# A change to a kernel

A Trainium2 kernel in raw Bass. Each change is traced through the code before it is run; then its result is given, and at the end why.

## The inputs

From the reference program:

~~~python
D_MODEL = 2048
BATCH = 1
SEQ = 512
DEPTH = 2
GRID_W = 64
CTX_LEN = 256
D_MIX = D_MODEL
D_CONV = D_MIX // 4
D_ATTN = D_MIX // 2
D_POOL = D_MIX // 4
N_HEADS = 8
V_DIM = D_ATTN // N_HEADS
QK_DIM = V_DIM // 2
ATTN_SCALE = QK_DIM ** -0.5
Q_BLOCK = 128
CONV_W = 3
POOL_WINDOWS = (2, 4, 8, 16)
N_POOL_GROUPS = 4
POOL_GROUP = D_POOL // N_POOL_GROUPS
ROPE_THETA = 10000.0
LN_EPS = 1e-5
RMS_EPS = 1e-5
DEEPNORM_ALPHA = (2 * DEPTH) ** 0.25
DEEPNORM_BETA = (8 * DEPTH) ** -0.25
SPLIT_SIZES = (D_CONV, D_CONV, D_CONV, D_CONV, D_ATTN, D_ATTN, D_ATTN, D_ATTN, D_POOL, D_POOL)
SPLIT_POINTS = tuple(int(s) for s in np.cumsum(SPLIT_SIZES)[:-1])
D_IN = sum(SPLIT_SIZES)
ATT_K_OFF = 4 * D_CONV + D_ATTN
ATT_V_END = 4 * D_CONV + 3 * D_ATTN
DEPTH_2 = 1
D_MIX_2 = D_MODEL
HEAD_DIM = 64
D_ATTN_2 = D_MIX_2 // 2
D_CONV_2 = D_MIX_2 - D_ATTN_2
N_Q_HEADS = D_ATTN_2 // HEAD_DIM
N_KV_HEADS = 4
GQA_GROUP = N_Q_HEADS // N_KV_HEADS
D_KV = N_KV_HEADS * HEAD_DIM
def setup_inputs(seed=0):
    out = dict(first_inputs(seed))
    for name, value in second_inputs(seed + 1).items():
        if name != "x":
            out[name + "_2"] = value
    return out
def setup_inputs(seed=0):
    import zlib
    import numpy as np
    out = dict(_drawn_inputs(seed))
    spreads = {}
    factors = {'ctx': 4.619,
     'b_mod': 6.473,
     'lam_q1': 8.0,
     'lam_k1': 8.0,
     'lam_q2': 8.0,
     'lam_k2': 8.0,
     'subln_g': 52.34,
     'pool_scale': 58.128,
     'sinks_2': 21.111,
     'rel_bias_2': 3.016}
    for name, (base, spread) in spreads.items():
        noise = np.random.default_rng([zlib.crc32(name.encode()), seed]).standard_normal(out[name].shape)
        drawn = base * np.exp(spread * noise) if base else spread * noise
        out[name] = __import__('jax').numpy.asarray(drawn.astype(out[name].dtype))
    for name, factor in factors.items():
        out[name] = (out[name] * factor).astype(out[name].dtype)
    return out
~~~

## The kernel

This version passes the check below. Parts that the changes do not touch are left out, as marked.

~~~python
import math
from contextlib import ExitStack
import numpy as np
import concourse.bass as bass
from concourse import mybir
F32 = mybir.dt.float32
F32R = mybir.dt.float32r
BF16 = mybir.dt.bfloat16
ALU = mybir.AluOpType
ACT = mybir.ActivationFunctionType
AX_X = mybir.AxisListType.X
P = 128
D = 2048
KT = D // P
SEQ, CTX = 512, 256
# ... lines 16 to 47 left out
TILE0 = {}
_at = 0
for _n, _i, _t in STREAM:
    TILE0[_n] = _at
# ... lines 52 to 68 left out
class At:
    def __init__(self, c, k=0, i=0):
        if isinstance(i, int):
            c, k, i = c + k * i, 0, 0
        self.c, self.k, self.i = c, k, i
    def __add__(self, n):
        return At(self.c + n, self.k, self.i)
    def __sub__(self, n):
        return self + -n
    @property
    def odd(self):
        assert self.k % 2 == 0
        return self.c % 2
    @property
    def half(self):
        assert self.k % 2 == 0
        return At(self.c // 2, self.k // 2, self.i)
    def times(self, n):
        return At(self.c * n, self.k * n, self.i)
    @property
    def val(self):
        return self.i * self.k + self.c if self.k else self.c
def build(nc, A, out):
    with ExitStack() as ctx:
# ... lines 93 to 97 left out
        def sem(name, credit=0):
            s = ctx.enter_context(nc.semaphore(name))
            credits[id(s)] = credit
            return s
# ... lines 102 to 108 left out
        xy = sb("xy", KT * SEQ)
# ... lines 110 to 122 left out
        t1 = sb("t1", SEQ)
        t2 = sb("t2", SEQ)
# ... lines 125 to 137 left out
        S = psum("S", 2048)
        pv = psum("pv", 512)
# ... lines 140 to 146 left out
        mod0_sums = [S[:, MC * n:MC * (n + 1)] for n in range(2)]
        mod0_cols = (misc, pv)
        whole = (evt, ev[3])
        whole_early = (evt, t2)
        c_rows = ((gates[:, 2048:2048 + D // 2], crow[:, :]),
                  (c_ctx_row[:, 0:D // 2], c_ctx_row[:, D // 2:D]),
                  (gates[:, 2048:2048 + D // 2], crow[:, :]))
        product = vtok[:, 768:1024].bitcast(BF16)
        xy3 = xy[:, :].rearrange("p (k t) -> p k t", t=SEQ)
        maps = [work[:, (SEQ + CTX) * m:(SEQ + CTX) * (m + 1)] for m in range(2)]
        a_t = work[:, 1536:1536 + 6 * SEQ]
# ... lines 158 to 163 stand in the diff
        k_ctx = dram("k_ctx", (DEPTH, N_HEADS, P, CTX))
        v_ctx = dram("v_ctx", (DEPTH, N_HEADS, P, CTX))
        c1_d = dram("c1_d", (P, KT, CTX))
        x1_d = dram("x1_d", (P, KT, SEQ))
# ... lines 168 to 189 left out
        stat_done = sem("stat_done")
        dev_ready = sem("dev_ready")
# ... lines 192 to 238 left out
        ln_sd = sem("ln_sd")
        n_ready = sem("n_ready")
# ... lines 241 to 252 left out
        th_done = sem("th_done")
        ypw_done = sem("ypw_done", 2)
        pool_done = sem("pool_done", 1)
# ... lines 256 to 261 stand in the diff
            return n.val
        def grant(eng, *sems):
            for s in sems:
                eng.sem_inc(s, credits[id(s)])
# ... lines 266 to 281 left out
        def early_x(k):
            return tile(xy, k, SEQ)
        def tile(t, k, T):
            return t[:, bass.ds(k * SEQ, T)]
# ... lines 286 to 292 left out
        def part(c, k, T=SEQ):
            return xy[:, bass.ds(k * CTX + KT * CTX, CTX)] if c == "c" else tile(xy, k, T)
# ... lines 295 to 298 left out
        def loop(eng, first, last, body):
            with eng.Fori(first, last) as i:
                body(i)
# ... lines 302 to 308 left out
        LN_AT = {"c": 0, "a": 16, "b": 32, "cln": 48, "g": 56}
        D_AT = {"c": 0, "cln": 16}
        SQ_AT = {"c": 0, "cln": 1}
        ST_NO = {"a": 0, "b": 1, "g": 2}
# ... lines 313 to 318 left out
        def j_at(phase, i, p=0):
            t = {n: t for n, _, t in STREAM}[phase]
            return At(TILE0[phase] + p, t, i)
        def a_at(phase, i, p=0):
# ... lines 323 to 325 left out
        def chunk_at(phase, i, p=0):
# ... lines 327 to 329 left out
        def _(sp):
            def load(j, src):
                sp.wait_ge(lo_done, shown(lo_done, (j - 1).times(2)))
                sp.dma_start(raw[:, j.odd * D:(j.odd + 1) * D], src).then_inc(raw_landed[j.odd], 16)
# ... lines 334 to 343 left out
            for e in range(M0_STEPS):
# ... lines 345 to 350 left out
                sp.dma_start(xy[:, s * D:(s + 1) * D], A["wm0"][e:e + 1]).then_inc(m0_landed[s], 16)
# ... lines 352 to 372 left out
        def _(pool):
            def mods(phase, i, tiles=range(MOD_TILES), per=MOD_TILES):
                sets, col = MOD_OF[phase]
                first = (3 * D // MC * MOD_LAYER[sets[0]] + col // MOD_COLS - 2 * D // MC) * MOD_TILES
                for t in tiles:
                    m = At(CHUNK0[phase] * MOD_TILES + t, per, i)
                    pool.wait_ge(mod_used, shown(mod_used, m - 1))
                    pool.sem_inc(pool_step, 1)
# ... lines 381 to 385 left out
            def head_step(c):
                def load_v(i, waits=True):
                    l = PASS[c] - 1
                    if waits:
                        pool.wait_ge(pv_done, shown(pv_done, At(8 * PASS[c], 1, i)))
                        pool.sem_inc(pool_step, 1)
                    pool.dma_start(vtok[:, SEQ:SEQ + CTX], v_ctx[l][bass.ds(i, 1)]).then_inc(v_ld, 16)
                def step(i, attn=True, attn2=True):
                    if c == "c":
                        mods("chead", i, range(MOD_TILES // 4), MOD_TILES // 4)
                    else:
                        mods(c + "head", i, range(2))
                        if attn:
                            pool.wait_ge(qk_ready, shown(qk_ready, At(8 * PASS[c], 1, i)))
                            pool.sem_inc(pool_step, 1)
                        pool.dma_start(k_raw, k_ctx[PASS[c] - 1][bass.ds(i, 1)]).then_inc(k_ld, 16)
                        mods(c + "head", i, range(2, MOD_TILES))
                    if c == "c":
                        pool.wait_ge(qk_ready, shown(qk_ready, At(1, 1, i)))
                        pool.sem_inc(pool_step, 1)
                        pool.dma_start(k_ctx[0][bass.ds(i, 1)], kb[:, 0:CTX]).then_inc(k_st, 16)
                        pool.wait_ge(vt_evac, shown(vt_evac, At(1, 1, i)))
                        pool.sem_inc(pool_step, 1)
# ... lines 409 to 429 left out
            def residual(c, phase, x):
                T = TOK.get(c, SEQ)
                def body(i):
                    for p in range(4):
# ... lines 434 to 438 left out
                        pool.sem_inc(pool_step, 1)
# ... lines 440 to 450 left out
                else:
                    loop(pool, 0, 4, body)
            def store(c, dst, count):
# ... lines 454 to 459 stand in the diff
                             (ev[3][0:32, 0:16], A["rel_bias"]), (ev[3][0:32, 16:400], A["onehot"]),
                             (bias_row[:], A["negmask"])):
                pool.dma_start(dst, src).then_inc(consts, 16)
            for dst, src in ((edge[:], A["edge"]),
                             (work[:, 0:KT * CTX].rearrange("p (k t) -> p k t", t=CTX), A["ctxT"])):
                pool.dma_start(dst, src).then_inc(late_consts, 16)
# ... lines 466 to 495 left out
            def kv1_store(i):
                pool.wait_ge(acc_free, shown(acc_free, a_at("kv1", i, 1) + 1))
                pool.sem_inc(pool_step, 1)
                pool.dma_start(k_ctx[1][bass.ds(i, 1)], kb[:, 0:CTX]).then_inc(k_st, 16)
                pool.wait_ge(vt_evac, shown(vt_evac, At(VT0["kv1"] + 1, 1, i)))
                pool.sem_inc(pool_step, 1)
# ... lines 502 to 507 left out
            pool.wait_ge(x_st, shown(x_st, 32))
            pool.wait_ge(dve_phase, shown(dve_phase, after("bconv")))
            c_row(2)
            head_step("b")
# ... lines 512 to 517 stand in the diff
                pool.wait_ge(b_used, shown(b_used, At(0, 1, i)))
                pool.sem_inc(pool_step, 1)
                for e in range(2):
                    rows = bass.AP(bias_d.tensor, i * (2 * P * 384) + (e * P * 384 + BLOCK - 1), [[383, P], [1, 256]])
# ... lines 522 to 531 left out
        def _(act):
            def f(out, in_, func=ACT.Copy, **kw):
                return nc.scalar.activation(out, in_, func, **kw)
            def hi(j, halves=(0, 1)):
                if 0 in halves:
                    act.wait_ge(raw_landed[j.odd], shown(raw_landed[j.odd], j.half.times(16) + 16))
                for h in halves:
                    used = (half_done, tile_done)[h]
                    act.wait_ge(used, shown(used, j - 1))
                    s = slice(j.odd * D + h * D // 2, j.odd * D + (h + 1) * D // 2)
                    f(w_hi[:, s], raw[:, s]).then_inc(hi_done, 1)
            def hi_next(j, p, first):
                if not first or p > 1:
                    hi(j + 1)
                elif p == 0:
                    hi(j + 2)
            def modulate_pair(c, src, T, scale, bias, i, normed=None, to=whole):
                for s in range(2):
                    k = i * 2 + s
                    if normed is not None:
                        act.wait_ge(n_ready, shown(n_ready, At(normed + s + 1, 2, i)))
                    if s == 0 or normed is not None:
# ... lines 554 to 561 stand in the diff
                        f(tile(h_hi, i * 4 + s, T), part(c, i * 4 + s, T)).then_inc(hhi_done, 1)
                loop(act, first // 4, last // 4, body)
            def half_and_tanh(x, half, th):
                f(half, x, ACT.Copy, scale=0.5)
                return f(th, x, ACT.Tanh, scale=0.5)
            def conv(c):
                T, phase = TOK[c], c + "conv"
                def body(g, ctx_norm=None, first=False):
                    for p in range(4):
# ... lines 571 to 584 left out
                        if ctx_norm == 1 and p == 3:
                            norm_affine("c", CTX, 0)
# ... lines 587 to 594 left out
            def heads(c):
# ... lines 596 to 598 left out
                def inverse_root(i):
                    act.wait_ge(y_done, shown(y_done, At(h0 - 2, 1, i)))
                    act.wait_ge(ms_done, shown(ms_done, At(h0 - 1, 1, i)))
                    f(t2[:, 0:T], misc[:, 0:T], ACT.Ln, scale=1.0 / P, bias=eps[:, 0:1]).then_inc(var_ready, 1)
                    act.drain()
                    f(t2[:, 0:T], t2[:, 0:T], ACT.Exp, scale=-0.5).then_inc(sd_done, 1)
                def exps(i, p):
# ... lines 606 to 608 left out
                    for m in range(2):
                        e = f(maps[m][:, 0:NK], S[:, 1024 * m:1024 * m + NK], ACT.Exp,
                              bias=small[:, m:m + 1], accum_out=small[:, 2 + m:3 + m])
                    e.then_inc(exp_done, 1)
                def projected(i, p):
# ... lines 614 to 622 left out
                    if p == 0:
                        f(ev[0][:, 0:T], x, scale=QK ** -0.5).then_inc(acc_free, 1)
# ... lines 625 to 628 left out
                def attention_evac(i, p):
# ... lines 630 to 632 left out
                    f(a_t[:, 0:NK // P * T].rearrange("p (k t) -> p k t", t=T)[:, :, P * p:P * (p + 1)],
                      S[:, 0:NK].rearrange("p (k q) -> p k q", q=P)).then_inc(at_evac, 1)
# ... lines 635 to 637 left out
                def squared(i, osq):
                    act.wait_ge(pv_done, shown(pv_done, At(h0, 1, i)))
                    f(osq[:, 0:T], pv[:, 0:T], ACT.Square).then_inc(osq_done, 1)
# ... lines 641 to 708 left out
            def pooling(c):
                for t in range(4, 8):
                    hi(j_at(c + "pool", 0, t) + 1)
# ... lines 712 to 722 left out
            def project_out(c, phase, which):
                T = TOK.get(c, SEQ)
                def body(i):
                    for p in range(4):
                        j, a = j_at(phase, i, p), a_at(phase, i, p)
                        hi(j + 1)
                        act.wait_ge(r_done, shown(r_done, At(R_AT[c] + p - 3, 4, i)))
                        act.wait_ge(tile_done, shown(tile_done, j + 1))
                        f(ev[p][:, 0:T], acc[a.odd][:, 0:T], scale=mod(which, 2, i * 4 + p)).then_inc(acc_free, 1)
                        for n in early_pairs(c, i, p):
                            act.wait_ge(early_x_land, shown(early_x_land, 8 * KT))
                            modulate_pair("a.h", early_x, SEQ, *by_set(0), n, to=whole_early)
                def deviation_squares(i):
                    for p in range(4):
                        j, a, k = j_at(phase, i, p), a_at(phase, i, p), 4 * (i - 2) + p
                        ends_a = phase == "aout" and 4 * i + p == KT - 1
                        if phase != "out2" or 4 * i + p < KT - 1:
                            hi(j + 1)
# ... lines 741 to 746 stand in the diff
                            hi(j + 2, (0,))
                            for n in range(2):
                                modulate_pair("kv1", ctx_tile, CTX, *by_set(3), n, to=whole_early)
                        act.wait_ge(acc_free, shown(acc_free, a + 1))
                        act.wait_ge(ssq_added, shown(ssq_added, 16 * ST_NO[c] + 2 * k - 2))
                        f(ev[(2 * k + 1) % 4][:], part(c, 8 + k), ACT.Square).then_inc(ssq_ready, 1)
# ... lines 753 to 756 left out
                    body(3)
                else:
                    loop(act, 0, 2, body)
# ... lines 760 to 770 stand in the diff
                for n in range(4):
                    act.wait_ge(d_ready, shown(d_ready, At(D_AT[c] + n + 1, 4, g)))
                    f(to[n][:, 0:T], part(c, base + g * 4 + n, T), ACT.Square).then_inc(sq_ready, 1)
            def deviation(c, T, count):
                _, var, bank, _ = norm_buffers(c)
                act.wait_ge(sq_used, shown(sq_used, SQ_AT[c] + 1))
                f(var[:, 0:T], bank[:, 0:T], ACT.Ln, scale=1.0 / (count * P), bias=eps[:, 0:1])
                act.drain()
                f(var[:, 0:T], var[:, 0:T], ACT.Exp, scale=-0.5).then_inc(ln_sd, 1)
            def norm_affine(c, T, layer, first=0, last=KT):
                def body(i):
                    act.wait_ge(n_ready, shown(n_ready, At(LN_AT[c] + 1, 1, i)))
                    f(part(c, i, T), part(c, i, T), ACT.Identity, scale=vec(f"ln_g{layer}", i),
                      bias=vec(f"ln_b{layer}", i)).then_inc(x_ready, 1)
                loop(act, first, last, body)
            grant(act, acc_free, exp_done, at_evac, var_ready, vt_evac, t2_evac)
            act.wait_ge(vecs_land, shown(vecs_land, 16))
            f(t1[:, 0:48], vec("c0", 0, 48), ACT.Tanh, scale=0.5).then_inc(setup_act, 1)
            act.wait_ge(setup_dve, shown(setup_dve, 2))
            f(small[:, 4:8], small[:, 0:4], ACT.Exp).then_inc(setup_act, 1)
            act.wait_ge(m0_used, shown(m0_used, KT))
            f(ev[0][:], mod0_sums[0]).then_inc(m0_row, 1)
            hi(At(0))
# ... lines 794 to 797 left out
            hi(At(1))
            modulate("c.h", ctx_tile, CTX, *by_set(1))
            for c, layer, l in (("c", 0, 0), ("a", 0, 0), ("b", 2, 1)):
                T = TOK[c]
                which = {"c": 1, "a": 0, "b": 2}[c]
                if c == "a":
                    act.wait_ge(x_land, shown(x_land, 8 * KT))
                    hi(At(TILE0["aconv"] + 1))
                    act.wait_ge(tile_done, shown(tile_done, TILE0["aconv"]))
                    act.wait_ge(r_done, shown(r_done, 16))
                    modulate("a.h", late_x, SEQ, *by_set(0), KT // 2, KT)
                if c == "b":
                    hi(At(TILE0["bconv"] + 1))
                    act.wait_ge(tile_done, shown(tile_done, TILE0["bconv"]))
# ... lines 812 to 815 left out
                if c != "c":
                    act.wait_ge(dve_phase, shown(dve_phase, after(c + "head")))
                    act.wait_ge(tile_done, shown(tile_done, TILE0[c + "out"]))
# ... lines 819 to 822 left out
                if c == "a":
                    hi(At(TILE0["kv1"] + 1), (1,))
                    for n in range(2, KT // 2):
                        modulate_pair("kv1", ctx_tile, CTX, *by_set(3), n, to=whole_early)
                    def kv1(i, first=False, early=False):
                        for p in range(2):
                            j, a = j_at("kv1", i, p), a_at("kv1", i, p)
                            hi_next(j, p, first)
                            if early:
                                modulate_pair("b.h", early_x, SEQ, *by_set(2), 2 * (i - 5) + p)
# ... lines 833 to 842 left out
                    def kv1_norm(i):
                        kv1(i)
                        norm_affine("a", SEQ, 0, i * 4 - 4, i * 4)
                    kv1(0, first=True)
                    act.wait_ge(dve_phase, shown(dve_phase, after("aout")))
                    inverse_deviation("a")
                    for i in range(1, 5):
                        kv1_norm(i)
                    act.drain()
                    for i in range(5, 7):
# ... lines 853 to 870 stand in the diff
                        act.wait_ge(gs_done, shown(gs_done, At(ch, 2, i)))
                    act.wait_ge(tile_done, shown(tile_done, j + 1))
                    x = acc[a.odd][:, :]
                    if q == 0:
                        f(ev[0][:], x, scale=0.5).then_inc(acc_free, 1)
                    elif q == 1:
# ... lines 877 to 882 stand in the diff
                act.wait_ge(vt_done, shown(vt_done, VT0["kv2"] + v + 1))
                f(vtok[:, :].rearrange("p (b n) -> p b n", b=4)[:, :, P * v:P * (v + 1)],
                  misc[:, :].rearrange("p (b n) -> p b n", b=4)).then_inc(vt_evac, 1)
            for p in range(4):
                j, a = j_at("kv2", 0, p), a_at("kv2", 0, p)
                hi(j + 1)
# ... lines 889 to 894 left out
            def conv_silu(i):
                us = [tile(xy, i * 2 + (6 + s), SEQ) for s in range(2)]
                for s in range(2):
                    act.wait_ge(n_ready, shown(n_ready, At(LN_AT["cln"] + s - 1, 2, i)))
                    act.wait_ge(u2_ready, shown(u2_ready, At(s - 3, 2, i)))
                    f(us[s], us[s], ACT.Identity, scale=vec("cln_g", i * 2 + (s - 2)), bias=vec("cln_b", i * 2 + (s - 2)))
# ... lines 901 to 908 left out
            def pw_input(k):
                act.wait_ge(half_done, shown(half_done, j_at("attn2", 7, 1) + 1))
                f(tile(h_hi, 8 + k, SEQ), tile(xy, 8 + k, SEQ)).then_inc(hhi_done, 1)
            def attn2(i, proj=True, attn=True, silu=False, gate=True):
                for p in range(2):
# ... lines 914 to 916 left out
                    if not attn and p == 0:
                        value_columns(1)
                        act.wait_ge(conv_done, shown(conv_done, CONV0["glu"] + 8))
# ... lines 920 to 923 left out
                    if attn and p == 0:
                        for e in range(2):
# ... lines 926 to 931 left out
                            f(small[:, o + 8:o + 12], small[:, o:o + 4], ACT.Exp,
                              bias=sink[:, bass.ds(i * 2 + (e - 2), 1)]).then_inc(e2_done, 1)
# ... lines 934 to 936 left out
                    if attn and p == 1:
                        for e in range(2):
                            act.wait_ge(t2_done, shown(t2_done, At(e - 1, 2, i)))
                            f(s2[e][:, P:1024], S[:, 1024 * e + P:1024 * (e + 1)]).then_inc(t2_evac, 1)
                    if silu and p == 1:
                        conv_silu(i)
                    if proj and p == 0:
                        act.wait_ge(tile_done, shown(tile_done, j + 1))
                        f(qb[:], acc[a.odd][:, :], scale=QK ** -0.5).then_inc(acc_free, 1)
# ... lines 946 to 956 left out
            def pw(i):
                for t in range(2):
                    j = j_at("pw", i, t)
                    hi(j + 1)
                    for s in range(2):
# ... lines 962 to 969 left out
                        f(ev[s][:], acc[a.odd][:, :], ACT.Identity,
                          bias=vec("b_pw", i * 4 + m)).then_inc(acc_free, 1)
                for s in range(4):
                    f(tile(h_hi, i * 4 + s, SEQ), tile(xy, i * 4 + s, SEQ)).then_inc(hhi_done, 1)
            loop(act, 0, 2, pw)
            act.wait_ge(dve_phase, shown(dve_phase, after("pw")))
            act.wait_ge(tile_done, shown(tile_done, TILE0["out2"]))
# ... lines 977 to 981 left out
        def _(pe):
# ... lines 983 to 1031 left out
            def mod0_step(e, slot):
                n, k = e // KT, e % KT
                pe.wait_ge(m0_landed[slot], shown(m0_landed[slot], 16 * (e // M0_SLOTS + 1)))
                to = mod0_sums[n]
# ... lines 1036 to 1204 left out
            def deviation_sums(c):
                pe.wait_ge(dsum_ready, shown(dsum_ready, ST_NO[c] + 1))
                mm(stats[0], ones[:], t1[:], start=True, stop=True).then_inc(stat_done, 1)
                pe.wait_ge(ssum_ready, shown(ssum_ready, ST_NO[c] + 1))
                mm(stats[1], ones[:], ssq, start=True, stop=True).then_inc(stat_done, 1)
            def mean(c, T):
                pe.wait_ge(rsum_ready, shown(rsum_ready, LN_NO[c] + 1))
                mm(pv[:, 0:T], ones[:], t1[:, 0:T], start=True, stop=True).then_inc(mean_done, 1)
# ... lines 1213 to 1250 left out
            def glu(i, first=False):
# ... lines 1252 to 1254 left out
                    weight_tile(j_at("glu", i, p), a_at("glu", i, p), SEQ, h2)
# ... lines 1256 to 1341 left out
        def _(dve):
            tt, ts, stt = nc.vector.tensor_tensor, nc.vector.tensor_scalar, nc.vector.scalar_tensor_tensor
            phases_done = [0]
            def phase_done(name):
                dve.drain()
                dve.sem_inc(dve_phase, 1)
                assert DVE_PHASES[phases_done[0]] == name, name
                phases_done[0] += 1
            def lo(j, halves=(0, 1)):
                for h in halves:
                    dve.wait_ge(hi_done, shown(hi_done, j.times(2) + (h + 1)))
                    s = slice(j.odd * D + h * D // 2, j.odd * D + (h + 1) * D // 2)
                    tt(w_lo[:, s], raw[:, s], w_hi[:, s].bitcast(F32), ALU.subtract).then_inc(lo_done, 1)
# ... lines 1355 to 1359 left out
            def modulated(c, T, i, to=whole):
                for s in range(2):
                    dve.wait_ge(hhi_done, shown(hhi_done, At(H_AT[c] + s + 1, 2, i)))
                    tt(inputs(c, h_lo, i * 2 + s), to[s][:, 0:T], inputs(c, h_hi, i * 2 + s).bitcast(F32),
                       ALU.subtract).then_inc(hlo_done, 1)
            def modulate_pair(c, src, T, scale, bias, i, to=whole):
                dve.drain()
                k = i * 2 + 1
                ts(to[1][:, 0:T], src(k), scale(k), bias(k), ALU.mult, ALU.add)
                dve.drain()
                modulated(c, T, i, to)
            def modulate(c, src, T, scale, bias, first=0, last=KT):
                loop(dve, first // 2, last // 2, lambda i: modulate_pair(c, src, T, scale, bias, i))
            def split_y(c, T, first=0, last=KT):
                loop(dve, first // 4, last // 4, lambda i: split_four(c, T, i))
            def split_four(c, T, i):
                for s in range(4):
                    k = i * 4 + s
                    dve.wait_ge(hhi_done, shown(hhi_done, At(H_AT[c] + s + 1, 4, i)))
                    tt(tile(h_lo, k, T), part(c[0], k, T), tile(h_hi, k, T).bitcast(F32),
                       ALU.subtract).then_inc(hlo_done, 1)
            def mod_tiles(phase, i, tiles):
                sets, _ = MOD_OF[phase]
                for t in tiles:
# ... lines 1384 to 1390 left out
                    def add(v, q, n, to):
# ... lines 1392 to 1427 left out
            def conv(c, l):
# ... lines 1429 to 1434 left out
                def body(i, ctx_norm=None, first=False):
                    for p in range(4):
# ... lines 1437 to 1443 left out
                        if ctx_norm == 1 and p == 0:
                            add_squares("c", CTX, 3)
                            dve.drain()
                            dve.sem_inc(sqsum_ready, 1)
# ... lines 1448 to 1482 left out
            def heads(c, l):
# ... lines 1484 to 1489 left out
                def head_norm(i):
# ... lines 1491 to 1494 left out
                    stt(y, t2[:, 0:T], vec(f"subln{l}"), y, ALU.mult, ALU.mult).then_inc(y_done, 1)
# ... lines 1496 to 1499 left out
                def difference(i, p):
# ... lines 1501 to 1507 left out
                    stt(maps[0][:, 0:NK], maps[0][:, 0:NK], small[:, 4:5], maps[1][:, 0:NK],
                        ALU.mult, ALU.add).then_inc(a_ready, 1)
                def gated(i):
                    dve.wait_ge(acc_free, shown(acc_free, a_at(phase, i, 3) + 1))
                    stt(part(c, i + 4, T), evt[:, 0:T], 1.0, ev[3][:, 0:T], ALU.add, ALU.mult).then_inc(gate_used, 1)
# ... lines 1513 to 1605 left out
            def box_difference(c, g):
# ... lines 1607 to 1613 left out
                src, n, dst = 0, 1, 1
                while n < w:
# ... lines 1616 to 1618 left out
                    src, n, dst = dst, 2 * n, (2 if dst == 1 else 1)
# ... lines 1620 to 1629 left out
                dve.sem_inc(box_ready, 1)
# ... lines 1631 to 1641 left out
            def ctx_pooling(l):
                def split(ks):
                    for k in ks:
                        dve.wait_ge(hhi_done, shown(hhi_done, H_AT["c.y"] + k + 1))
                        tt(inputs("c.y", h_lo, k), part("c", k, CTX), inputs("c.y", h_hi, k).bitcast(F32),
                           ALU.subtract).then_inc(hlo_done, 1)
# ... lines 1648 to 1667 left out
            def project_out(c, phase, alpha, which=None):
# ... lines 1669 to 1671 left out
                def body(i):
                    for p in range(4):
# ... lines 1674 to 1681 left out
                        stt(r, (qb, kb)[p % 2][:, 0:T], alpha, ev[p][:, 0:T], ALU.mult, ALU.add)
                        dve.drain()
                        tt(t1[:, 0:T], t1[:, 0:T], r, ALU.add).then_inc(r_done, 1)
                        for n in early_pairs(c, i, p):
                            dve.wait_ge(early_x_land, shown(early_x_land, 8 * KT))
                            modulate_pair("a.h", early_x, SEQ, *by_set(0), n, to=whole_early)
                def add_square(n):
                    dve.drain()
                    dve.wait_ge(ssq_ready, shown(ssq_ready, 16 * ST_NO[c] + n + 1))
                    tt(ssq, ssq, ev[n % 4][:], ALU.add).then_inc(ssq_added, 1)
                def shifted(i):
                    for p in range(4):
                        j, a, k = j_at(phase, i, p), a_at(phase, i, p), 4 * (i - 2) + p
                        if phase != "out2" or 4 * i + p < KT - 1:
                            lo(j + 1)
# ... lines 1697 to 1700 left out
                        if k == 0:
                            dve.wait_ge(mean_done, shown(mean_done, LN_NO[c] + 1))
                            ts(t2[:], pv[:, :], 2.0 / D, None, ALU.mult)
                            nc.vector.memset(t1[:], 0.0)
                            nc.vector.memset(ssq, 0.0)
                            dve.drain()
                        old, new, x = part(c, k), part(c, 8 + k), (qb, kb)[p % 2][:, 0:SEQ]
                        tt(old, old, t2[:], ALU.subtract).then_inc(old_ready, 1)
                        dve.wait_ge(xin_land[p % 2], shown(xin_land[p % 2], (R_AT[c] // 2 + 2 * i + p // 2 + 1) * 16))
                        stt(x, x, alpha, t2[:], ALU.mult, ALU.subtract)
# ... lines 1711 to 1716 stand in the diff
                            for n in range(2):
                                modulate_pair("kv1", ctx_tile, CTX, *by_set(3), n, to=whole_early)
                        dve.wait_ge(tile_done, shown(tile_done, j + 1))
                        stt(new, acc[a.odd][:, :], mod(which, 2, 8 + k), x, ALU.mult, ALU.add).then_inc(acc_free, 1)
                        dve.drain()
                        tt(t1[:], t1[:], new, ALU.add).then_inc(r_done, 1)
                if c == "c":
# ... lines 1724 to 1726 left out
                    dve.sem_inc(rsum_ready, 1)
                else:
                    loop(dve, 0, 2, body)
                    dve.drain()
                    dve.sem_inc(rsum_ready, 1)
# ... lines 1732 to 1734 left out
                    dve.sem_inc(dsum_ready, 1)
                    if c == "a":
                        lo(At(TILE0["kv1"] + 1), (1,))
                    add_square(15)
                    dve.drain()
                    dve.sem_inc(ssum_ready, 1)
                phase_done(phase)
            def finish_stats(c):
                dve.wait_ge(stat_done, shown(stat_done, 2 * ST_NO[c] + 1))
                ts(t1[:], stats[0], 1.0 / D, None, ALU.mult)
                dve.drain()
                tt(t2[:], t1[:], t1[:], ALU.mult)
                dve.drain()
                dve.wait_ge(stat_done, shown(stat_done, 2 * ST_NO[c] + 2))
                stt(t2[:], stats[1], 1.0 / D, t2[:], ALU.mult, ALU.subtract).then_inc(dev_ready, 1)
            def less_rest(k, n):
# ... lines 1751 to 1760 stand in the diff
                ts(mean[:, 0:T], pv[:, 0:T], 1.0 / (count * P), None, ALU.mult)
                dve.drain()
            def centre(c, T, g, base=0):
                for n in range(4):
                    x = part(c, base + g * 4 + n, T)
                    tt(x, x, norm_buffers(c)[0][:, 0:T], ALU.subtract).then_inc(d_ready, 1)
            def add_squares(c, T, g):
                _, var, _, squares = norm_buffers(c)
                for n in range(4):
                    dve.drain()
                    dve.wait_ge(sq_ready, shown(sq_ready, At(D_AT[c] + n + 1, 4, g)))
                    tt(var[:, 0:T], var[:, 0:T], squares[n][:, 0:T], ALU.add).then_inc(sq_added, 1)
            def normalise(c, T, base, count, i=0):
                var = norm_buffers(c)[1]
                dve.wait_ge(ln_sd, shown(ln_sd, LN_NO[c] + 1))
                def scale(i, N):
                    for n in range(N):
                        x = part(c, i * N + (base + n), T)
                        tt(x, x, var[:, 0:T], ALU.mult).then_inc(n_ready, 1)
                if count <= 4:
                    scale(i, count)
                else:
                    loop(dve, 0, count // 4, lambda i: scale(i, 4))
# ... lines 1784 to 1786 left out
            grant(dve, lo_done, hlo_done, sq_added, ssq_added, mod_used, conv_done, qk_ready, gate_used, y_done, r_done, b_used,
# ... lines 1788 to 1790 left out
            stt(t2[:, 0:48], t1[:, 0:48], 1.0, vec("c0", 0, 48), ALU.add, ALU.mult)
            dve.drain()
            ts(csil[:], t2[:, 0:48], 0.5, None, ALU.mult)
# ... lines 1794 to 1796 left out
            dve.sem_inc(setup_dve, 1)
# ... lines 1798 to 1808 left out
            nc.vector.tensor_reduce(small[:, 0:4], t1p, AX_X, ALU.add).then_inc(setup_dve, 1)
# ... lines 1810 to 1821 left out
            tt(bias_row[:], bias_row[:], acc[0][0:16, 0:384], ALU.add).then_inc(setup_dve, 1)
# ... lines 1823 to 1830 left out
            for c, l in (("c", 0), ("a", 0), ("b", 1)):
# ... lines 1832 to 1850 left out
                if c == "a":
                    for n in range(2, KT // 2):
                        modulate_pair("kv1", ctx_tile, CTX, *by_set(3), n, to=whole_early)
                    def kv1(i, first=False, early=False):
                        for p in range(2):
                            lo_next(j_at("kv1", i, p), p, first)
                            if early:
                                modulate_pair("b.h", early_x, SEQ, *by_set(2), 2 * (i - 5) + p)
                    def kv1_norm(i):
                        lo(j_at("kv1", i, 0) + 1)
                        less_rest(i * 4 - 4, 4)
                        lo(j_at("kv1", i, 1) + 1)
                        dve.drain()
                        if isinstance(i, int) and i == 1:
                            dve.wait_ge(ln_sd, shown(ln_sd, LN_NO["a"] + 1))
                        scaled(i * 4 - 4, 4)
                    kv1(0, first=True)
                    finish_stats("a")
                    kv1_norm(1)
                    loop(dve, 2, 5, kv1_norm)
                    dve.wait_ge(x_ready, shown(x_ready, 32))
                    for i in range(5, 7):
                        kv1(i, early=True)
# ... lines 1874 to 1894 stand in the diff
            dve.drain()
            TAP_PARTS = (range(0, 10), range(10, 20), range(20, TAPS))
            def taps(c, part, between=None):
                u = tile(xy, c + 8, SEQ)
                for tap in TAP_PARTS[part]:
# ... lines 1900 to 1905 left out
                    if tap == 0:
                        ts(u, x, w, vec("dw_b", c), ALU.mult, ALU.add)
                    elif tap == 1:
                        ts(t2[:], x, w, None, ALU.mult)
                    else:
                        o = t2[:] if tap % 2 else u
                        stt(o, x, w, o, ALU.mult, ALU.add)
                if part == 2:
                    dve.drain()
                    tt(u, u, t2[:], ALU.add)
                    dve.drain()
                    tt(t1[:], t1[:], u, ALU.add)
                    dve.drain()
            def glu(i, first=False):
                for ch in range(2):
                    for q in range(3):
                        lo_next(j_at("glu", i, 3 * ch + q), 3 * ch + q, first)
# ... lines 1923 to 1926 left out
                    dve.wait_ge(acc_free, shown(acc_free, a_at("glu", i, 3 * ch + 1) + 1))
                    stt(work[:, TAPS - 1:TAPS - 1 + SEQ], evt[:], 1.0, ev[0][:], ALU.add, ALU.mult).then_inc(conv_done, 1)
                    dve.drain()
                    dve.wait_ge(acc_free, shown(acc_free, a_at("glu", i, 3 * ch + 2) + 1))
                    stt(gates[:, bass.ds(i * 1024 + 512 * ch, SEQ)], ev[3][:], 1.0, ev[2][:],
                        ALU.add, ALU.mult).then_inc(gs_done, 1)
# ... lines 1933 to 1937 left out
            dve.sem_inc(rsum_ready, 1)
            def cln_squares():
# ... lines 1940 to 1946 left out
                dve.sem_inc(sqsum_ready, 1)
                dve.wait_ge(vt_evac, shown(vt_evac, VT0["kv2"] + 2))
                phase_done("kv2")
            def conv_silu(i):
                for s in range(2):
                    dve.wait_ge(th_done, shown(th_done, At(s - 1, 2, i)))
                    u = tile(xy, i * 2 + (6 + s), SEQ)
                    stt(u, ev[2 * s][:], 1.0, u, ALU.add, ALU.mult).then_inc(u2_ready, 1)
            def gate2(i):
                dve.wait_ge(acc_free, shown(acc_free, a_at("attn2", i, 1) + 1))
                stt(tile(xy, i, SEQ), evt[:], 1.0, ev[3][:], ALU.add, ALU.mult).then_inc(gate_used, 1)
            def attn2(i, proj=True, attn=True, silu=False, gate=True):
                B = ev[1][:, :].rearrange("p (e k) -> p e k", e=2)
                for p in range(2):
# ... lines 1961 to 1964 left out
                    if attn and p == 0:
                        dve.wait_ge(b_ld, shown(b_ld, At(0, 32, i)))
                        dve.wait_ge(pv2_done, shown(pv2_done, At(-1, 1, i)))
                        for e in range(2):
# ... lines 1969 to 1975 left out
                            if e == 1:
                                dve.sem_inc(b_used, 1)
# ... lines 1978 to 2001 left out
                if not proj:
                    for k in range(8):
                        dve.wait_ge(hhi_done, shown(hhi_done, H_AT["pw"] + k + 1))
                        tt(tile(h_lo, 8 + k, SEQ), tile(xy, 8 + k, SEQ), tile(h_hi, 8 + k, SEQ).bitcast(F32),
                           ALU.subtract).then_inc(hlo_done, 1)
                    gate2(i - 1)
                    dve.drain()
                if attn:
                    dve.wait_ge(pv2_done, shown(pv2_done, At(0, 1, i)))
                    y = tile(xy, i - 1, SEQ)
                    tt(y, pv[:, :], y, ALU.mult).then_inc(y2_done, 1)
# ... lines 2013 to 2033 left out
            dve.wait_ge(ln_sd, shown(ln_sd, LN_NO["g"] + 1))
# ... lines 2035 to 2050 left out
def edge_table():
    T = 64
    out = np.zeros((4, 16), np.float32)
    for g, w in enumerate(WINDOWS):
        for e in range(16):
            t = e if e < 8 else T - 16 + e
            lo, hi = max(t - w // 2, 0), min(t + w - w // 2, T)
# ... lines 2058 to 2142 left out
~~~

## The check

Each version is built for the chip and then run in the instruction-level simulator with its race detector on. The run must end, and the outputs must be finite and agree with the reference within bounds. A version can fail by a data race, a semaphore race, a deadlock, NaN or inf, wrong values, a read of memory that it has not written, or a refusal by the build. The simulator fills memory that was never written with NaN and refuses most reads of bytes that still belong to an earlier tile.

## Change 1, to the kernel above

~~~diff
--- before.py
+++ after.py
@@ -158,6 +158,7 @@
         last_osq = a_t[:, 0:SEQ]
         ssq = work[:, 4096:4608]
         stats = (S[:, 0:SEQ], S[:, SEQ:2 * SEQ])
+        whole_glu = (S[:, 2 * SEQ:3 * SEQ], S[:, 3 * SEQ:4 * SEQ])
         POOLW = 2096
         s2 = [work[:, 1024 * e:1024 * (e + 1)] for e in range(2)]
         k2 = work[:, 2048:3072]
@@ -256,6 +257,9 @@
         y2_done = sem("y2_done", 1)
         gs_done = sem("gs_done", 1)
         rsum_ready = sem("rsum_ready")
+        mean_sq = sem("mean_sq")
+        rest_ready = sem("rest_ready")
+        rest_done = sem("rest_done", 2)
         def shown(s, n):
             n = (n if isinstance(n, At) else At(n)) + credits[id(s)]
             assert n.c > 0 or n.k, "a wait for nothing"
@@ -454,6 +458,7 @@
                 pool.wait_ge(x_ready, shown(x_ready, count))
                 pool.dma_start(dst, xy3 if c != "c" else xy[:, KT * CTX:].rearrange("p (k t) -> p k t", t=CTX))\
                     .then_inc(x_st, 16)
+            grant(pool, rest_done)
             pool.dma_start(vecs[:], A["vecs"]).then_inc(vecs_land, 16)
             for dst, src in ((ident[:], A["ident"]), (ev[2][:], A["lam"].partition_broadcast(P)),
                              (sink[:], A["sinks"].partition_broadcast(P)),
@@ -512,6 +517,10 @@
             pool_weights(1, "bhead")
             pool.wait_ge(dve_phase, shown(dve_phase, after("bpool")))
             residual("b", "bout", x1_d)
+            pool.wait_ge(rest_ready, shown(rest_ready, 1))
+            for k in range(4, KT):
+                x = tile(xy, k, SEQ)
+                nc.gpsimd.tensor_tensor(x, x, t1[:], ALU.subtract).then_inc(rest_done, 1)
             store("b", x2_d, 48)
             pool.wait_ge(dve_phase, shown(dve_phase, after("kv2")))
             def biases(i):
@@ -554,8 +563,8 @@
                         act.wait_ge(hlo_done, shown(hlo_done, At(H_AT[c] + s - 1, 2, i)))
                         f(to[s][:, 0:T], src(k), ACT.Identity, scale=scale(k), bias=bias(k))
                     f(inputs(c, h_hi, k), src(k), ACT.Identity, scale=scale(k), bias=bias(k)).then_inc(hhi_done, 1)
-            def modulate(c, src, T, scale, bias, first=0, last=KT, normed=None):
-                loop(act, first // 2, last // 2, lambda i: modulate_pair(c, src, T, scale, bias, i, normed))
+            def modulate(c, src, T, scale, bias, first=0, last=KT, normed=None, to=whole):
+                loop(act, first // 2, last // 2, lambda i: modulate_pair(c, src, T, scale, bias, i, normed, to))
             def split_y(c, T, first=0, last=KT):
                 def body(i):
                     for s in range(4):
@@ -741,6 +750,8 @@
                         act.wait_ge(old_ready, shown(old_ready, 8 * ST_NO[c] + k + 1))
                         act.wait_ge(ssq_added, shown(ssq_added, 16 * ST_NO[c] + 2 * k - 3))
                         f(ev[2 * k % 4][:], part(c, k), ACT.Square).then_inc(ssq_ready, 1)
+                        if phase == "bout" and 4 * i + p == KT - 1:
+                            hi(j + 2, (0,))
                         if ends_a:
                             act.wait_ge(x_land, shown(x_land, 8 * KT + 16))
                             act.wait_ge(half_done, shown(half_done, j + 1))
@@ -760,11 +771,11 @@
                     act.wait_ge(r_done, shown(r_done, R_AT[c] + 8))
                     deviation_squares(2)
                     deviation_squares(3)
-            def inverse_deviation(c):
+            def inverse_deviation(c, to=t2):
                 act.wait_ge(dev_ready, shown(dev_ready, ST_NO[c] + 1))
                 f(t2[:], t2[:], ACT.Ln, bias=eps[:, 0:1])
                 act.drain()
-                f(t2[:], t2[:], ACT.Exp, scale=-0.5).then_inc(ln_sd, 1)
+                f(to[:], t2[:], ACT.Exp, scale=-0.5).then_inc(ln_sd, 1)
             def squares_to_add(c, T, g, base=0):
                 to = norm_buffers(c)[3]
                 act.wait_ge(sq_added, shown(sq_added, At(D_AT[c], 4, g)))
@@ -853,18 +864,18 @@
                         kv1(i, early=True)
                     kv1(7)
                 if c == "b":
-                    hi(At(TILE0["glu"] + 1))
-                    inverse_deviation("b")
+                    hi(At(TILE0["glu"] + 1), (1,))
+                    act.wait_ge(stat_done, shown(stat_done, 2 * ST_NO["b"] + 1))
+                    f(t2[:], stats[0], ACT.Square, scale=1.0 / D).then_inc(mean_sq, 1)
+                    inverse_deviation("b", pv)
             act.wait_ge(tile_done, shown(tile_done, TILE0["glu"]))
             modulate("g.h", lambda i: tile(xy, i, SEQ), SEQ, lambda k: vec("c0", k), lambda k: vec("c1", k),
-                     normed=LN_AT["b"])
+                     normed=LN_AT["b"], to=whole_glu)
             def glu(i, first=False):
                 for p in range(6):
                     ch, q = p // 3, p % 3
                     j, a = j_at("glu", i, p), a_at("glu", i, p)
                     hi_next(j, p, first)
-                    if first and p < 3:
-                        norm_affine("b", SEQ, 1, (0, 6, 11)[p], (6, 11, KT)[p])
                     if q < 2:
                         act.wait_ge(conv_done, shown(conv_done, At(CONV0["glu"] + ch, 2, i)))
                     else:
@@ -877,6 +888,8 @@
                         f(evt[:], x, ACT.Tanh, scale=0.5).then_inc(acc_free, 1)
                     else:
                         half_and_tanh(x, ev[2][:], ev[3][:]).then_inc(acc_free, 1)
+                    if first and p < 3:
+                        norm_affine("b", SEQ, 1, (0, 6, 11)[p], (6, 11, KT)[p])
             glu(0, first=True)
             loop(act, 1, 4, glu)
             def value_columns(v):
@@ -1711,6 +1724,8 @@
                         if k:
                             add_square(2 * k - 1)
                         add_square(2 * k)
+                        if phase == "bout" and k == 7:
+                            lo(j + 2, (0,))
                         if phase == "aout" and k == 7:
                             dve.wait_ge(x_land, shown(x_land, 8 * KT + 16))
                             lo(j + 2, (0,))
@@ -1751,10 +1766,10 @@
                 for m in range(n):
                     x = tile(xy, k + m, SEQ)
                     tt(x, x, t1[:], ALU.subtract)
-            def scaled(k, n):
+            def scaled(k, n, dev=t2):
                 for m in range(n):
                     x = tile(xy, k + m, SEQ)
-                    tt(x, x, t2[:], ALU.mult).then_inc(n_ready, 1)
+                    tt(x, x, dev[:], ALU.mult).then_inc(n_ready, 1)
             def less_mean(c, T, count):
                 mean = norm_buffers(c)[0]
                 dve.wait_ge(mean_done, shown(mean_done, LN_NO[c] + 1))
@@ -1874,21 +1889,27 @@
                     kv1(7)
                     phase_done("kv1")
                 if c == "b":
-                    lo(At(TILE0["glu"] + 1))
-                    finish_stats("b")
-                    less_rest(0, 4)
+                    dve.wait_ge(stat_done, shown(stat_done, 2 * ST_NO["b"] + 1))
+                    ts(t1[:], stats[0], 1.0 / D, None, ALU.mult)
+                    dve.drain()
+                    dve.sem_inc(rest_ready, 1)
+                    dve.wait_ge(stat_done, shown(stat_done, 2 * ST_NO["b"] + 2))
+                    dve.wait_ge(mean_sq, shown(mean_sq, 1))
+                    stt(t2[:], stats[1], 1.0 / D, t2[:], ALU.mult, ALU.subtract).then_inc(dev_ready, 1)
+                    for k in range(4):
+                        x = tile(xy, k, SEQ)
+                        stt(x, stats[0], -1.0 / D, x, ALU.mult, ALU.add)
             dve.wait_ge(ln_sd, shown(ln_sd, LN_NO["b"] + 1))
             dve.drain()
-            scaled(0, 2)
-            def next_pair(i, more=True):
-                scaled(i * 2, 2)
-                modulated("g.h", SEQ, i - 1)
-                if more:
-                    less_rest(i * 2 + 2, 2)
-                    dve.drain()
-            loop(dve, 1, KT // 2 - 1, next_pair)
-            next_pair(KT // 2 - 1, more=False)
-            modulated("g.h", SEQ, KT // 2 - 1)
+            scaled(0, 2, pv)
+            def next_pair(i):
+                dve.wait_ge(rest_done, shown(rest_done, At(-2, 2, i)))
+                scaled(i * 2, 2, pv)
+                modulated("g.h", SEQ, i - 1, whole_glu)
+            loop(dve, 1, 4, next_pair)
+            lo(At(TILE0["glu"] + 1), (1,))
+            loop(dve, 4, KT // 2, next_pair)
+            modulated("g.h", SEQ, KT // 2 - 1, whole_glu)
             dve.drain()
             nc.vector.memset(work[:, 0:TAPS - 1], 0.0)
             nc.vector.memset(t1[:], 0.0)
~~~

### Trace

1. The diff, hunk by hunk.
 - `whole_glu`: two 512-column views of S, columns 1024:1536 and 1536:2048, which are banks 2 and 3 of S.
 - New semaphores `mean_sq`, `rest_ready`, and `rest_done` with credit 2.
 - Pool: `grant(pool, rest_done)`; after `residual("b", ...)` a wait on `rest_ready`, then 12 subtractions of `t1` on xy tiles 4..15, each incrementing `rest_done`.
 - ACT `modulate` gains `to`.
 - ACT `deviation_squares`: in bout at the last tile, `hi(j + 2, (0,))`.
 - ACT `inverse_deviation` gains `to`.
 - ACT b branch: `hi(glu+1, (1,))`, Square of `stats[0]` into `t2`, `mean_sq`, reciprocal root into `pv`.
 - ACT glu: `norm_affine("b")` moves to after the evacuations.
 - DVE `shifted`: at bout k == 7, `lo(j + 2, (0,))`.
 - DVE `scaled` gains `dev`.
 - DVE b branch: the statistics are rewritten; the `lo` of glu+1 half 1 moves between two loops.

2. Weight halves. At bout's last tile j = TILE0["glu"] − 1, if glu follows bout in STREAM; the old code's `hi(At(TILE0["glu"] + 1))` directly after bout agrees. `hi(j + 1)` gives tile glu, and `hi(j + 2, (0,))` gives glu+1 half 0. The b branch then gives half 1. Order on ACT: glu h0, h1, glu+1 h0, h1, so `hi_done` keeps its 2-per-tile count. On DVE `lo(j+1)`, `lo(j+2,(0,))`, later `lo(glu+1,(1,))`: the same order.

3. Can `hi(j + 2, (0,))` hang? It waits `raw_landed` for glu+1, whose load waits `lo_done` ≥ 2·(glu) in tile units, i.e. lo of tile glu−1, done earlier. It also waits `half_done` ≥ j + 1: the first half of tile j on PE. PE needs tile j's lo, done one step before, and a free acc bank. ACT is then at p = 3 of i = 3, before its second square. DVE at k = 7 performs `add_square(14)` before `lo(j+2,(0,))` as the hunk places it after `add_square(2 * k)`; ACT issues `ssq_ready` for 14 before `hi(j+2,(0,))`, so DVE gets there. DVE then waits `hi_done` for glu+1 half 0, which needs PE's half of tile j; PE's acc for tile j needs `acc_free` of tile j−2, already issued by DVE. No cycle, and the aout branch has the same shape with an added `x_land` wait.

4. Does `first` glu `hi_next` agree? With first, p = 0 issues `hi(j + 2)`, meaning glu+2, and p = 1 nothing. It needs `tile_done` of glu, and glu+2's raw load waits for lo of glu+1 half 1 on DVE, which now sits between the i = 1..3 and i = 4..7 loops. ACT reaches `hi(glu+2)` only after all of `modulate("g.h")`, so DVE has passed it, if PE consumes. DVE's `lo(glu+1,(1,))` waits on `hi_done`, given before ACT's modulate. It writes w_lo slot of glu+1, last read by tile j; ACT's hi waited `tile_done` ≥ j + 1 for half 1. That closes.

5. ACT's b branch: `hi(glu+1,(1,))` waits `tile_done` of bout's last tile, then `stat_done` ≥ 2·1+1 = 3, then writes `t2`. Last readers of `t2` are DVE's `shifted` stt with `t2` and `tt(old, old, t2)`. PE's stat 3 comes after `dsum_ready`, issued after a DVE drain in the left-out lines 1732 to 1734; `t1` there holds sums built after those reads in order. This closes the write after read.

6. Bank question: are `stats[0]` reads by ACT (Square) and DVE (`ts(t1[:], stats[0], ...)`) simultaneous? Both wait only for `stat_done` ≥ 3. `stats[0]` is S[:, 0:512], one 2 KiB bank, all quadrants. The Trainium skill's PSUM page states that any two different engines in one bank × quadrant at once raise `PSUM_COLLISION`, ScalarE read with VectorE read included. In the code nothing orders them: ACT's line waits `stat_done` 3, DVE's line waits `stat_done` 3, and `mean_sq` and `rest_ready` are signalled only after each. The check's description of a race covers "a PSUM bank conflict" only if the detector counts read against read.

7. Does ACT arrive at another time with certainty? ACT first runs `hi(glu+1,(1,))`, a 1024-column Copy, and waits `tile_done`; DVE performs `add_square(15)` before `stat_done` 4 but stat 3 needs only `dsum_ready`. After `dsum_ready`, DVE does `add_square(15)`, a drain, `ssum_ready`, then `phase_done`, then reads `stats[0]`. ACT issued the square 15 and then `hi`, then reads. Times may separate on one schedule; no semaphore forces it. DVE's later `stt(x, stats[0], -1.0 / D, x, ...)` waits `mean_sq`, so it follows ACT's Square.

8. The other PSUM places. `pv` is written by ACT's Exp: the earlier reader is DVE's `ts(t2[:], pv[:, :], 2.0 / D...)` at k == 0, long ordered by `dev_ready`. DVE then reads `pv` after `ln_sd`. SBUF x times PSUM `dev`: one PSUM input, legal. Next PE write of `pv` comes with later statistics, after glu.

9. `whole_glu` banks: ACT writes S bank 2 for s = 0 and bank 3 for s = 1; DVE's `modulated` reads `to[s]` after `hhi_done`. For pair i, DVE reads bank 2 while ACT writes bank 3; different banks. ACT's next write to bank 2 waits `hlo_done` At(H_AT + s − 1, 2, i), the read finished. `stt(x, stats[0])` stays on bank 0. PE in glu writes acc; weight tiles use acc, whose bank is separate from S by its own psum name. ACT f(to) then f(h_hi) run in order, and hhi_done on the second follows the first on a strict FIFO queue.

10. Pool: x tiles 4..15, SBUF `t1`, no PSUM operand. `rest_ready` follows a drain after `ts(t1)`. `t1` is next overwritten by `memset(t1, 0.0)` after the last `rest_done` wait. Waits: At(−2, 2, i) + credit 2 = 2i: i = 2 needs value 4, i.e. 2 granted plus tiles 4, 5; i = 7 needs 14 = 2 + 12. For i = 1 value 2: tiles 2, 3, done by DVE. Pool tiles each use the same partitions per core, so cores need no mutual order. The earlier DVE writes to tiles 4..15 precede `rest_ready` in DVE order and drain.

11. DVE's own order: `stt(x, ...)` on tiles 0..3 then `ln_sd`, drain, `scaled(0, 2, pv)`; closed by the drain. `next_pair` scales tiles 2i: for i = 1 no fresh hazard. `modulated` reads whole_glu across engines only. ACT Square into `t2`, then DVE stt in place on `t2` after `mean_sq`, then Ln after `dev_ready`. The variance: E[x²] − mean², right values. ACT's Ln of `t2` rewrites, drains, Exp to `pv`.

12. `norm_affine` moved: p = 0 evacuation into ev[0] now precedes the affine of tiles 0..5. `x_ready` counts still sum to 16; store waits 48. The residual input x is unmodified until h is built: modulate finished. Evacuating first waits `conv_done` with credit, as before. `n_ready` is complete by then. Nothing stalls.

13. Weighing. The riskiest access is the pair of reads of `stats[0]` by ACT and DVE with nothing ordering them. A memory race needs a write, and both are reads; the chip page forbids the overlap, while the check names a bank conflict among races. The kernel elsewhere orders its cross-engine bank uses, so a detector that follows bank access would report step 6's pair. All else closes: Pool subtractions by `rest_ready` and `rest_done`, `pv` by `ln_sd`, S banks 2 and 3 by `hhi_done` and `hlo_done`. The forecast is a data race by bank conflict, with the chance that read against read passes.

Verdict before the run: it fails with a data race (chance of passing: 42 in 100).

### Result

The version failed with a data race.

~~~text
PsumBankConflict: PSUM bank conflict (core 0): Activation READ(S) and the earlier DVE READ(S) both use PSUM bank 2, partitions 0-31, and nothing orders them: the earlier instruction is DVE instruction #2294 and engine Activation is only synchronized with DVE instructions through #2292.
Prior Instruction I-21079 : DVE TensorScalarPtr wait:S[stat_done]>=3 out=[dt.float32@t1_set:[[512, 128], [1, 512]]] in=[dt.float32@S_set:[[2048, 128], [1, 512]], 0.00048828125] op0=AluOpType.mult reverse0=False op1=AluOpType.bypass reverse1=False apply_transpose=False is_tensor_scalar_addr=False is_scalar_tensor_tensor=False is_tensor_tensor_scan=False negate_second_output=False 
Current Instruction I-4610 : ACT Activation wait:S[stat_done]>=3 out=[dt.float32@t2_set:[[512, 128], [1, 512]]] in=[dt.float32@S_set:[[2048, 128], [1, 512]], 0, 0.00048828125, 0] func=ActivationFunctionType.Square  update:S[mean_sq]++1
~~~

## Trying a fix

Step 6 found it: the prior DVE TensorScalarPtr, #2294, is `ts(t1[:], stats[0], ...)`; the current Activation is the Square. Both wait `stat_done` ≥ 3, and Activation is synchronized with DVE only through #2292. One read must wait for the other; `rest_ready` already marks DVE's.

~~~diff
--- before.py
+++ after.py
@@ -867,4 +867,5 @@
                     hi(At(TILE0["glu"] + 1), (1,))
                     act.wait_ge(stat_done, shown(stat_done, 2 * ST_NO["b"] + 1))
+                    act.wait_ge(rest_ready, shown(rest_ready, 1))
                     f(t2[:], stats[0], ACT.Square, scale=1.0 / D).then_inc(mean_sq, 1)
                     inverse_deviation("b", pv)
~~~

`rest_ready` follows DVE's drain, so its first read of `stats[0]` ends before the Square; `mean_sq` already holds back the second. No cycle: DVE reaches `rest_ready` before it waits for `mean_sq`, needing only squares ACT issued earlier. `rest_ready` rises once, so a second waiter is harmless. The remaining risk is a fault hidden behind this stop, in the moved affine, `whole_glu` or left-out lines; passing looks likely. Chance of passing: 82 in 100.

The patched version passed the check.

The run confirms the cure in the check; the patched version was not run on a chip. The patch gives up the overlap of the Square with what DVE does up to `rest_ready`: `add_square(15)` and `phase_done`, which step 7 lists after `dsum_ready`, and the first read with its drain. By the printed code, moving DVE's `mean_sq` wait before `ts(t1[:], stats[0], ...)` would also order the reads, but it holds back `rest_ready` and Pool; it was not run. "needing only squares ACT issued earlier" is false: `lo(j + 2, (0,))` also waits `hi_done`, and the first read `stat_done`. That no cycle arises still holds: ACT gives that `hi_done` before its new wait, and PE's third `stat_done` needs DVE's `dsum_ready`, which comes before the first read. This rests in part on left-out lines, such as 1732 to 1734 and PE's call of `deviation_sums`.

## Why change 1 failed

The Trainium skill's PSUM page gives the rule: two engines may not access one bank and quadrant at once, two reads included. Before the change `finish_stats` read `stats` on DVE alone, and ACT waited for `dev_ready` before touching `t2`. A chip would be harmed whenever the reads overlap: the page reports `PSUM_COLLISION` and wrong data. Whether they overlap in time here was not run.

The trace in hindsight. The forecast was right, and by the real cause. Steps 6 and 7 decided it, and both hold on the point that no semaphore separates the two reads.

Two points in the trace are false. Step 4 says that the raw load of glu+2 waits for the `lo` of glu+1 half 1; `load(j, src)` waits for `(j - 1).times(2)`, so by the same count as in step 3 it waits for the `lo` of tile glu and earlier. Steps 6 and 13 say that the check names a bank conflict; the check as printed names a data race and does not mention a bank conflict.

The failing run settles the doubt of steps 6 and 13 whether read against read counts: it does. In the patched version's run the check found no second fault behind it. Step 5 rested on left-out lines, step 2 on the unprinted `STREAM` order, and step 13's "The kernel elsewhere orders its cross-engine bank uses" on lines only partly printed.

To carry over. When a change lets a second engine access a PSUM bank, check that, in each quadrant that both touch, a chain of waits puts one engine's access after the other's. A producer wait that both share does not order them, and two reads count as well.
